# A change to a kernel

A Trainium2 kernel in Tile for eight cores. Each change is traced through the code before it is run; then its result is given, and at the end why.

## The inputs

From the reference program:

~~~python
D_MODEL = 1024
BATCH = 1
SEQ = 1024
DEPTH = 1
D_MIX = D_MODEL
D_CONV = D_MIX // 2
CONV_GROUPS = 8
CONV_GROUP_DIM = D_CONV // CONV_GROUPS
CONV_WIDTH = 3
GDN_HEADS = 4
GDN_HEAD_DIM = (D_MIX - D_CONV) // GDN_HEADS
GDN_WIDTH = GDN_HEADS * GDN_HEAD_DIM
GDN_CONV_WIDTH = 4
GDN_CHUNK = 64
D_FF = 2816
NORM_EPS = 1e-6
D_IN_PROJ = 3 * D_CONV + 4 * GDN_WIDTH + 2 * GDN_HEADS
kernel_name = 'hybrid_conv_gdn_macaron'
_drawn_inputs = setup_float32
def setup_float32(seed: int = 0) -> dict:
    key = jax.random.key(0)
    ks = jax.random.split(key, 20)
    nrm = lambda k_, shape, fan_in: jax.random.normal(k_, shape, jnp.float32) * (fan_in ** -0.5)
    gain = lambda k_, shape: 1.0 + 0.05 * jax.random.normal(k_, shape, jnp.float32)
    L = DEPTH
    return {
        'x': jax.random.normal(ks[0], (BATCH, SEQ, D_MODEL), jnp.float32),
        'ffn1_norm': gain(ks[1], (L, D_MODEL)),
        'ffn1_w_in': nrm(ks[2], (L, D_MODEL, 2 * D_FF), D_MODEL),
        'ffn1_w_out': nrm(ks[3], (L, D_FF, D_MODEL), D_FF),
        'mix_norm': gain(ks[4], (L, D_MODEL)),
        'w_mix_in': nrm(ks[5], (L, D_MODEL, D_IN_PROJ), D_MODEL),
        'conv_short_w': nrm(ks[6], (L, CONV_WIDTH, D_CONV), CONV_WIDTH),
        'conv_out_norm': gain(ks[7], (L, D_CONV)),
        'gdn_conv_w': nrm(ks[8], (L, GDN_CONV_WIDTH, 3 * GDN_WIDTH), GDN_CONV_WIDTH),
        'gdn_A_log': jnp.log(jax.random.uniform(ks[9], (L, GDN_HEADS), jnp.float32, 1.0, 16.0)),
        'gdn_dt_bias': 1.0 + 0.1 * jax.random.normal(ks[10], (L, GDN_HEADS), jnp.float32),
        'gdn_out_norm': gain(ks[11], (L, GDN_HEAD_DIM)),
        'w_mix_out': nrm(ks[12], (L, D_MIX, D_MODEL), D_MIX),
        'ffn2_norm': gain(ks[13], (L, D_MODEL)),
        'ffn2_w_in': nrm(ks[14], (L, D_MODEL, 2 * D_FF), D_MODEL),
        'ffn2_w_out': nrm(ks[15], (L, D_FF, D_MODEL), D_FF),
        'final_norm': gain(ks[16], (D_MODEL,)),
    }
def setup_float32(seed=0):
    import zlib
    import numpy as np
    out = dict(_drawn_inputs(seed))
    spreads = {}
    factors = {'gdn_A_log': 3.363, 'gdn_dt_bias': 8.0, 'gdn_out_norm': 3.82, 'ffn2_norm': 3.404}
    for name, (base, spread) in spreads.items():
        noise = np.random.default_rng([zlib.crc32(name.encode()), seed]).standard_normal(out[name].shape)
        drawn = base * np.exp(spread * noise) if base else spread * noise
        out[name] = __import__('jax').numpy.asarray(drawn.astype(out[name].dtype))
    for name, factor in factors.items():
        out[name] = (out[name] * factor).astype(out[name].dtype)
    return out
def setup_inputs():
    return {k: jnp.asarray(v).astype(jnp.bfloat16) for k, v in setup_float32(0).items()}
~~~

## The kernel

This version passes the check below.

~~~python
import numpy as np
from concourse import mybir, bass
from concourse.masks import make_identity
from concourse.replica_groups import logical_to_physical_core_id, get_dma_mask_from_physical
from concourse.libnrt import PhysicalAddress
BF = mybir.dt.bfloat16
F32 = mybir.dt.float32
AF = mybir.ActivationFunctionType
OP = mybir.AluOpType
G8 = [list(range(8))]
POOL = mybir.EngineType.Pool
D = 1024
KD = 8
FH = 1408
NM = 11
H = 64
HL = 3
TH = H + HL
EPS = 1e-6
BIG = 1e30
def input_shard_spec():
    return {
        "ffn1_w_out": (None, "hbm", None),
        "ffn2_w_out": (None, "hbm", None),
    }
def _tables():
    i = np.arange(128)
    p, f = i[:, None], i[None, :]
    b8, b32, b64 = (p // 8 == f // 8), (p // 32 == f // 32), (p // 64 == f // 64)
    low = f < p
    tabs = [
        low & b8,
        low & b32 & ~b8,
        low & b64 & ~b32,
        (p <= f) & b64,
        np.where(low & b64, 0.0, BIG),
        np.where((p <= f) & b64, 0.0, -BIG),
        b64,
    ]
    return np.concatenate([np.asarray(t, np.float32) for t in tabs], axis=1)
def _peer_of(arm, rank):
    mine = arm.logical % 8
    phys = logical_to_physical_core_id(arm.logical - mine + rank, arm.node_id_4) % 128
    pa = PhysicalAddress.from_phys(phys, node_id=arm.node_id_4)
    return pa, get_dma_mask_from_physical(arm.pa.phys % 128, phys)
def _pair_send(tc, cc, dst, src, sem):
    for arm in tc.SwitchCoreId([POOL], n=128):
        pa, mask = _peer_of(arm, (arm.logical % 8) ^ 1)
        cc.remote_dma(dst, src, remote_sem=sem, pid=pa.pnc, routing_id=pa.rid, dma_engine_mask=mask)
        cc.wait_inc(sem, bin(mask).count("1"), acquire=[dst])
class _Plan:
    def __init__(self):
        self.clk = {"PE": 0.0, "V": 0.0, "S": 0.0}
        self.flags = {}
        self.cur = None
    def issue(self, eng, cols):
        cost = {"PE": max(0.034, cols * 0.00052), "V": 0.07 + cols * 0.00104, "S": 0.07 + cols * 0.00095}[eng]
        c = self.cur
        t = self.clk[eng]
        if c is not None:
            t = max(t, c.dep if eng == "PE" else max(c.dep, c.pe + 0.1), c.last.get(eng, 0.0))
        t += cost
        self.clk[eng] = t
        if c is not None:
            if eng == "PE":
                c.pe = t
            else:
                c.last[eng] = t + 0.1
            c.fin = max(c.fin, t)
    def mark(self, name):
        self.flags[name] = (self.cur.fin if self.cur is not None else 0.0) + 0.12
    def until(self, *names):
        while not all(n in self.flags for n in names):
            yield "blocked"
        if self.cur is not None:
            self.cur.dep = max([self.cur.dep] + [self.flags[n] for n in names])
            yield "dep"
    def run(self, *gens):
        live = [_Stream(g) for g in gens]
        while live:
            now = self.clk["PE"] + 0.05
            order = [s for s in live if s.dep <= now] + sorted((s for s in live if s.dep > now), key=lambda s: s.dep)
            for s in order:
                r = s.step(self)
                if r == "done":
                    live.remove(s)
                if r != "blocked":
                    break
            else:
                raise AssertionError("every stream is blocked")
class _Stream:
    def __init__(self, gen):
        self.gen, self.dep, self.pe, self.fin, self.last = gen, 0.0, 0.0, 0.0, {}
    def step(self, plan):
        plan.cur = self
        self.pe = self.fin = self.dep
        self.last = {}
        try:
            r = next(self.gen)
        except StopIteration:
            r = "done"
        plan.cur = None
        if r is None:
            self.dep = self.fin + 0.12
        elif isinstance(r, float):
            self.dep = self.fin + r
        return r
class _Timed:
    def __init__(self, eng, plan, name):
        self._e, self._p, self._n = eng, plan, name
    def __getattr__(self, attr):
        f = getattr(self._e, attr)
        if not callable(f):
            return f
        def call(*args, **kw):
            o = kw.get("out", args[0] if args else None)
            shape = getattr(o, "shape", None)
            if shape is not None and len(shape) > 1:
                self._p.issue(self._n, int(np.prod([int(v) for v in shape[1:]])))
            return f(*args, **kw)
        return call
def kernel(tc, ins, outs):
    nc = tc.nc
    out = outs[0]
    P, SP = nc.gpsimd, nc.sync
    plan = _Plan()
    V, S, PE = (_Timed(e, plan, n) for e, n in ((nc.vector, "V"), (nc.scalar, "S"), (nc.tensor, "PE")))
    tabs = _tables()
    tab_d = nc.inline_tensor(tabs, name="tabs")
    mk = np.ones((8, 12), np.float32)
    mk[0, 0:3] = 0.0
    mk[1, 6:9] = 0.0
    mask_d = nc.inline_tensor(mk, name="halo_mask")
    pid = nc.partition_id()
    hb_ = pid % 2
    peer = (pid + 9 - 2 * hb_) % 8
    with (
        tc.tile_pool(name="c", bufs=1) as cp,
        tc.tile_pool(name="w", bufs=1) as wp,
        tc.tile_pool(name="t", bufs=1) as tp,
        tc.tile_pool(name="mm", bufs=4, space=bass.MemoryType.PSUM) as pmm,
        tc.tile_pool(name="gd", bufs=1, space=bass.MemoryType.PSUM) as pgd,
    ):
        def mmt(shape, dt=F32):
            return pmm.tile(list(shape), dt, tag="mm", name="mm")
        def view(t, off, shape):
            n = int(np.prod(shape[1:]))
            t = t[:, off:off + n]
            return t.rearrange("p (a b) -> p a b", a=shape[1]) if len(shape) == 3 else t
        def gdt(a, *shapes, dt=F32):
            w = 512 if dt == F32 else 1024
            vs = [view(pgd.tile([128, w], dt, tag=f"gd{a}", name="gd", bufs=2), 0, sh) for sh in shapes]
            return vs if len(vs) > 1 else vs[0]
        two = range(2)
        recv1 = [cp.tile([128, KD, TH], BF, name=f"recv1{i}") for i in two]
        recv2 = [cp.tile([128, KD, H], BF, name=f"recv2{i}") for i in two]
        xx2 = [cp.tile([128, 2, KD, H], BF, name=f"xx2{i}") for i in two]
        recva = [cp.tile([128, 8, 192], BF, name=f"recva{i}") for i in two]
        recvs = [cp.tile([128, 8, 64], BF, name=f"recvs{i}") for i in two]
        ogs = cp.tile([128, 8, 512], BF, name="ogs")
        ogd = nc.dram_tensor("ogd", [8, 128, 512], BF)
        S.preload_act_table_set("natural_log_exp_and_others")
        shared = [recv1[i][:] for i in two] + [recv2[i][:] for i in two] + [xx2[i][:, 1] for i in two]
        shared += [recva[i][:] for i in two] + [recvs[i][:] for i in two] + [ogs[:], ogd[:, :, :]]
        with tc.collective(replica_groups=G8, shared_outs=shared, sems=12) as cc:
            era = tc.tile_pool(name="e1", bufs=1)
            ep = era.__enter__()
            x = ins["x"]
            xo = ep.tile([128, D], BF, name="xo")
            xp = ep.tile([128, D], BF, name="xp")
            xh = ep.tile([12, D], BF, name="xh")
            hm = cp.tile([12, 1], F32, name="hm")
            SP.dma_start(out=xo[0:64, :], in_=x[0, bass.ds(pid * H, H), :])
            SP.dma_start(out=xo[64:128, :], in_=x[0, bass.ds(pid * H + 512, H), :])
            SP.dma_start(out=xp[0:64, :], in_=x[0, bass.ds(peer * H, H), :])
            SP.dma_start(out=xp[64:128, :], in_=x[0, bass.ds(peer * H + 512, H), :])
            for i, c in enumerate((pid, peer)):
                S.dma_start(out=xh[6 * i:6 * i + 3, :], in_=x[0, bass.ds((c * H + (1024 - HL)) % 1024, HL), :])
                S.dma_start(out=xh[6 * i + 3:6 * i + 6, :], in_=x[0, bass.ds(c * H + (512 - HL), HL), :])
            S.dma_start(out=hm[:], in_=mask_d[bass.ds(pid, 1), :].rearrange("a b -> b a"))
            identt = cp.tile([128, 128], BF, name="identt")
            make_identity(nc, identt[:])
            ident = identt[:]
            rows = cp.tile([97, 128], BF, name="rows")
            r0 = 0
            for nm, n in (("ffn1_norm", 8), ("mix_norm", 8), ("ffn2_norm", 8), ("final_norm", 8),
                          ("conv_out_norm", 4), ("gdn_out_norm", 1), ("conv_short_w", 12), ("gdn_conv_w", 48)):
                src = ins[nm]
                while len(src.shape) > 1:
                    src = src[0] if src.shape[0] == 1 else src.flatten()
                P.dma_start(out=rows[r0:r0 + n, :], in_=src.rearrange("(a b) -> a b", b=128))
                r0 += n
            ald = cp.tile([128, 8], BF, name="ald")
            P.dma_start(out=ald[:, 0:4], in_=ins["gdn_A_log"][0:1, :].to_broadcast([128, 4]))
            P.dma_start(out=ald[:, 4:8], in_=ins["gdn_dt_bias"][0:1, :].to_broadcast([128, 4]))
            wba = cp.tile([128, KD, 8], BF, name="wba")
            wmi = ins["w_mix_in"][0].rearrange("(k p) n -> p k n", p=128)
            issued = []
            def ring():
                return wp.tile([128, 4096], BF, name="wblk", tag="wblk", bufs=10)
            def wdma(o, i):
                d = SP.dma_start(out=o, in_=i)
                if len(issued) >= 3:
                    tc.add_manual_dep(d.ins, issued[-3].ins.name,
                                      mybir.DependencyInfo(mybir.DependencyClass.Sync, mybir.DependencyReason.DATA), reason="")
                issued.append(d)
            def load_cols(src, w):
                t = ring()
                views = []
                for c in range(0, w, 256):
                    n = min(256, w - c)
                    v = t[:, c * 8:(c + n) * 8].rearrange("p (k n) -> p k n", k=8)
                    wdma(v, src[:, :, bass.ds(c, n)])
                    views.append(v)
                return lambda m, k: views[m // 2][:, k, (m % 2) * 128:(m % 2) * 128 + 128]
            def load_in(name):
                wi = ins[name + "_w_in"][0].rearrange("(k p) n -> p k n", p=128)
                res = []
                for c0, w in ((0, 512), (512, 512), (1024, 384)):
                    ga = load_cols(wi[:, :, bass.ds(hb_ * FH + c0, w)], w)
                    ua = load_cols(wi[:, :, bass.ds(hb_ * FH + (2816 + c0), w)], w)
                    res.append((ga, ua))
                return res
            def load_rows(src, nk):
                ts = []
                for k0 in range(0, nk, 4):
                    n = min(4, nk - k0)
                    t = ring()[:, 0:n * D].rearrange("p (k n) -> p k n", k=n)
                    for a in range(0, n, 2):
                        b = min(n, a + 2)
                        wdma(t[:, a:b], src[:, k0 + a:k0 + b])
                    ts.append(t)
                return lambda k, d: ts[k // 4][:, k % 4, d * 128:(d + 1) * 128]
            def load_out(name):
                return load_rows(ins[name + "_w_out"][0].rearrange("(m p) n -> p m n", p=128), NM)
            wmix = {}
            def load_mix(nm, c0):
                wmix[nm] = load_cols(wmi[:, :, c0:c0 + 512], 512)
            f1i = load_in("ffn1")
            tabA = ep.tile([128, 384], F32, name="tabA")
            tab = cp.tile([128, 512], F32, name="tab")
            S.dma_start(out=tabA[:], in_=tab_d[:, 0:384])
            S.dma_start(out=tab[:], in_=tab_d[:, 384:896])
            S.dma_start(out=wba[:], in_=wmi[:, :, 3584:3592])
            f1o = load_out("ffn1")
            load_mix("k", 2048)
            load_mix("v", 2560)
            load_mix("q", 1536)
            load_mix("cc", 512)
            load_mix("ch", 1024)
            onesd = cp.tile([128, 128], BF, name="onesd")
            ones1 = cp.tile([128, 128], BF, name="ones1")
            onesq = cp.tile([128, 128], BF, name="onesq")
            onesv = cp.tile([128, 128], BF, name="onesv")
            onesf = cp.tile([128, 128], F32, name="onesf")
            eps1 = cp.tile([128, 1], F32, name="eps1")
            epsq = cp.tile([128, 1], F32, name="epsq")
            V.memset(eps1[:], EPS)
            V.memset(onesd[:], 1.0 / D)
            V.memset(ones1[:], 1.0)
            V.memset(onesq[:], 128.0)
            V.memset(onesv[:], 1.0 / 128)
            V.memset(onesf[:], 1.0)
            V.memset(epsq[:], 128.0 * EPS)
            def rms_pow(out_, in_, eps, scale=1.0):
                n = in_.shape[0]
                S.activation(out_, in_, AF.Ln, bias=(epsq if eps > 2 * EPS else eps1)[:n], scale=scale)
                S.activation(out_, out_, AF.Exp, scale=-0.5)
            def sigmoid(dst, tmp, x):
                S.activation(tmp, x, AF.Exp, scale=-1.0)
                S.activation(tmp, tmp, AF.Ln, bias=1.0)
                S.activation(dst, tmp, AF.Exp, scale=-1.0)
            xnT = ep.tile([128, KD, 4, TH], BF, name="xnT")
            vec = cp.tile([128, 97], F32, name="vec")
            g_f1, g_mx, g_f2, g_fin = (vec[:, i * 8:(i + 1) * 8] for i in range(4))
            g_cv, g_gd = vec[:, 32:36], vec[:, 36:37]
            def x_norm(src, n, nm, eng):
                xn = ep.tile([128, D], BF, name="xn", bufs=3)
                ss = ep.tile([128, 1], F32, name="ss", bufs=3)
                if eng == "s":
                    S.activation(xn[:n], src[:n], AF.Square, accum_out=ss[:n])
                else:
                    V.scalar_tensor_tensor(out=xn[:n], in0=src[:n], scalar=1.0, in1=src[:n], op0=OP.mult, op1=OP.mult,
                                           accum_out=ss[:n])
                rs = ep.tile([128, 1], F32, name="rs", bufs=3)
                rms_pow(rs[:n], ss[:n], EPS, scale=1.0 / D)
                V.tensor_scalar(out=xn[:n], in0=src[:n], scalar1=rs[:n], scalar2=None, op0=OP.mult)
                ps = mmt((128, KD, n), BF)
                for k in range(KD):
                    PE.transpose(ps[:, k, :], xn[:n, k * 128:(k + 1) * 128], ident[:n, :n])
                return ps
            po_ = x_norm(xo, 128, "o", "s")
            vps = gdt(0, (128, 97), dt=BF)
            PE.transpose(vps[:], rows[:], ident[0:97, 0:97])
            V.tensor_copy(vec[:], vps[:])
            g4 = g_f1.unsqueeze(2).unsqueeze(3)
            def x_evac(ps, s):
                V.tensor_tensor(out=xnT[:, :, s:s + 2, HL:], in0=ps[:].rearrange("p k (a b) -> p k a b", a=2),
                                in1=g4.to_broadcast([128, KD, 2, H]), op=OP.mult)
            x_evac(po_, 0)
            V.tensor_scalar(out=xh[:], in0=xh[:], scalar1=hm[:], scalar2=None, op0=OP.mult)
            ph_ = x_norm(xh, 12, "h", "s")
            V.tensor_tensor(out=xnT[:, :, :, 0:HL], in0=ph_[:].rearrange("p k (a b) -> p k a b", a=4),
                            in1=g4.to_broadcast([128, KD, 4, HL]), op=OP.mult)
            x_evac(x_norm(xp, 128, "p", "v"), 2)
            def phase1(pool, fi, n, rhs, h):
                for m in range(NM):
                    ga, ua = fi[m // 4]
                    pg, pu = mmt((128, n)), mmt((128, n))
                    for w, ps in ((ga, pg), (ua, pu)):
                        for k in range(KD):
                            PE.matmul(ps[:], lhsT=w(m % 4, k), rhs=rhs(k), start=k == 0, stop=k == KD - 1)
                    sg = pool.tile([128, n], F32, name="sg", bufs=2)
                    sigmoid(sg[:], sg[:], pg[:])
                    V.tensor_tensor(out=sg[:], in0=pg[:], in1=sg[:], op=OP.mult)
                    V.tensor_tensor(out=h(m), in0=pu[:], in1=sg[:], op=OP.mult)
            def phase2(fo, h, n, sink):
                for dd in range(2):
                    ps = mmt((128, 4, n))
                    for d in range(4):
                        for m in range(NM):
                            PE.matmul(ps[:, d, :], lhsT=fo(m, dd * 4 + d), rhs=h(m), start=m == 0, stop=m == NM - 1)
                    sink(slice(dd * 4, dd * 4 + 4), ps)
            h1 = tp.tile([128, NM, 4 * TH], BF, name="hid", tag="hid", bufs=1)
            phase1(ep, f1i, 4 * TH, lambda k: xnT[:, k, :, :].rearrange("p a b -> p (a b)"), lambda m: h1[:, m, :])
            load_mix("cb", 0)
            load_mix("z", 3072)
            wmo = load_rows(ins["w_mix_out"][0].rearrange("(k p) n -> p k n", p=128), 8)
            tabb = cp.tile([128, 512], BF, name="tabb")
            V.tensor_copy(tabb[:, 0:384], tabA[:])
            V.tensor_copy(tabb[:, 384:512], tab[:, 384:512])
            tb = lambda i: tabb[:, min(i, 3) * 128:min(i, 3) * 128 + 128]
            tf = lambda i: tab[:, (i - 3) * 128:(i - 2) * 128]
            diag = cp.tile([128, 60, 128], BF, name="diag")
            P.tensor_tensor(out=diag[:], in0=ident.unsqueeze(1).to_broadcast([128, 60, 128]),
                            in1=vec[:, 37:97].unsqueeze(2).to_broadcast([128, 60, 128]), op=OP.mult)
            xT = cp.tile([128, KD, 2, TH], BF, name="xT")
            for src, n in ((xo, 128), (xh, 12)):
                ps = mmt((128, KD, n), BF)
                for k in range(KD):
                    PE.transpose(ps[:, k, :], src[:n, k * 128:(k + 1) * 128], ident[:n, :n])
                if n == 128:
                    V.tensor_copy(xT[:, :, :, HL:], ps[:].rearrange("p k (a b) -> p k a b", a=2))
                else:
                    V.tensor_copy(xT[:, :, :, 0:HL], ps[:, :, 0:6].rearrange("p k (a b) -> p k a b", a=2))
            adp = cp.tile([128, 2, 2], F32, name="adp")
            ald4 = ald[:].rearrange("p (c j h) -> p c j h", c=2, j=2)
            V.tensor_copy(adp[0:64], ald4[0:64, :, :, 0])
            V.tensor_copy(adp[64:128], ald4[64:128, :, :, 1])
            ea = cp.tile([128, 2], F32, name="ea")
            S.activation(ea[:], adp[:, 0, :], AF.Exp)
            seg = lambda s: (lambda m: h1[:, m, s * TH:(s + 1) * TH])
            b2 = lambda a, n=128: a.unsqueeze(1).to_broadcast([128, 2, n])
            st = [dict() for _ in two]
            until, mark = plan.until, plan.mark
            def ffn1_peer(a):
                send = tp.tile([128, KD, TH], BF, name="send1", tag="send", bufs=2)
                phase2(f1o, seg(2 + a), TH, lambda sl, ps: S.activation(send[:, sl, :], ps[:], AF.Copy, scale=0.5))
                _pair_send(tc, cc, recv1[a][:], send[:], cc.sems[a])
                xr = tp.tile([128, KD, TH], F32, name="xr", tag="f2k", bufs=3)
                P.tensor_tensor(out=xr[:], in0=recv1[a][:], in1=xT[:, :, a, :], op=OP.add)
                st[a]["xr"] = xr
            def ffn1_own(a):
                q = st[a]
                xr = q["xr"]
                hr = tp.tile([128, KD, TH], F32, name="hr", bufs=2)
                hb = tp.tile([128, KD, TH], BF, name="hb", bufs=2)
                sq = tp.tile([128, KD, TH], BF, name="sq", tag="sq", bufs=2)
                q.update(hr=hr, hb=hb, sq=sq)
                h = seg(a)
                for dd in two:
                    ps = mmt((128, 4, TH))
                    sl = slice(dd * 4, dd * 4 + 4)
                    for d in range(4):
                        for m in range(NM):
                            PE.matmul(ps[:, d, :], lhsT=f1o(m, dd * 4 + d), rhs=h(m), start=m == 0, stop=m == NM - 1)
                        if d < 3:
                            yield "free"
                    V.scalar_tensor_tensor(out=hr[:, sl, :], in0=ps[:], scalar=0.5, in1=xr[:, sl, :], op0=OP.mult, op1=OP.add)
                    S.activation(sq[:, sl, :], hr[:, sl, :], AF.Square)
                    V.tensor_tensor(out=hb[:, sl, :], in0=hr[:, sl, :], in1=g_mx[:, sl].unsqueeze(2).to_broadcast([128, 4, TH]), op=OP.mult)
                    yield "free"
            def rstd(a):
                q = st[a]
                sq, hb = q["sq"], q["hb"]
                ps = mmt((128, 128))
                for k in range(KD):
                    PE.matmul(ps[:, 0:TH], lhsT=onesd[:], rhs=sq[:, k, :], start=k == 0, stop=k == KD - 1)
                for hs in (slice(0, 64), slice(64, 128)):
                    for k in range(KD):
                        PE.matmul(ps[hs, 88:89], lhsT=sq[:, k, HL:], rhs=onesd[:, 0:1], start=k == 0, stop=k == KD - 1)
                    for k in range(KD):
                        PE.matmul(ps[hs, 80:88], lhsT=hb[:, k, HL:], rhs=wba[:, k, :], start=k == 0, stop=k == KD - 1)
                rb = tp.tile([128, TH], F32, name="rb", bufs=2)
                rms_pow(rb[:], ps[:, 0:TH], EPS)
                rt = tp.tile([128, 1], F32, name="rt", bufs=2)
                rms_pow(rt[:], ps[:, 88:89], EPS)
                ba = tp.tile([128, 2, 2], F32, name="ba", bufs=2)
                ps4 = ps[:, 80:88].rearrange("p (c j h) -> p c j h", c=2, j=2)
                V.tensor_scalar(out=ba[0:64], in0=ps4[0:64, :, :, 0], scalar1=rt[0:64], scalar2=None, op0=OP.mult)
                V.tensor_scalar(out=ba[64:128], in0=ps4[64:128, :, :, 1], scalar1=rt[64:128], scalar2=None, op0=OP.mult)
                q["rb"] = rb
                q["ba"] = ba
            def uproj(a, nm):
                hb, rb = st[a]["hb"], st[a]["rb"]
                dst = gp.tile([128, 4, TH], BF, name=f"u{nm}", tag="u", bufs=6)
                ps = mmt((128, 4, TH))
                for j in range(4):
                    for k in range(KD):
                        PE.matmul(ps[:, j, :], lhsT=wmix[nm](j, k), rhs=hb[:, k, :], start=k == 0, stop=k == KD - 1)
                    if j < 3:
                        yield "free"
                V.tensor_tensor(out=dst[:], in0=ps[:], in1=rb[:].unsqueeze(1).to_broadcast([128, 4, TH]), op=OP.mult)
                st[a]["u" + nm] = dst
                mark(f"{nm}{a}")
                yield "free"
            def gate(a):
                q = st[a]
                ba = q["ba"]
                t2 = lambda nm, w=2: gp.tile([128, w], F32, name=nm, bufs=2)
                sp, y, g = t2("sp"), t2("y"), t2("g")
                V.tensor_tensor(out=y[:], in0=ba[:, 1, :], in1=adp[:, 1, :], op=OP.add)
                V.scalar_tensor_tensor(out=sp[:], in0=y[:], scalar=-1.0, in1=y[:], op0=OP.mult, op1=OP.min)
                bexp, beta, nbeta = t2("bexp"), t2("beta"), t2("nbeta")
                S.activation(bexp[:], ba[:, 0, :], AF.Exp, scale=-1.0)
                S.activation(sp[:], sp[:], AF.Exp)
                S.activation(sp[:], sp[:], AF.Ln, bias=1.0)
                yield
                V.tensor_scalar(out=bexp[:], in0=bexp[:], scalar1=1.0, scalar2=None, op0=OP.add)
                V.reciprocal(beta[:], bexp[:])
                V.tensor_scalar(out=nbeta[:], in0=beta[:], scalar1=-1.0, scalar2=None, op0=OP.mult)
                V.scalar_tensor_tensor(out=sp[:], in0=y[:], scalar=0.0, in1=sp[:], op0=OP.max, op1=OP.add)
                V.scalar_tensor_tensor(out=g[:], in0=sp[:], scalar=-1.0, in1=ea[:], op0=OP.mult, op1=OP.mult)
                gm = gp.tile([128, 2, 2], F32, name="gm", bufs=2)
                V.memset(gm[:], 0.0)
                V.tensor_copy(gm[0:64, :, 0], g[0:64, :])
                V.tensor_copy(gm[64:128, :, 1], g[64:128, :])
                elm = gp.tile([128, 2, 2], F32, name="elm", bufs=2)
                V.memset(elm[:], 0.0)
                yield
                rowg = gdt(a, (128, 2, 128))
                gcp = gdt(a, (128, 8))
                PE.matmul(gcp[:, 0:2], lhsT=tf(3), rhs=g[:], start=True, stop=True)
                PE.matmul(gcp[:, 2:4], lhsT=tf(6), rhs=g[:], start=True, stop=True)
                PE.matmul(gcp[:, 4:8], lhsT=onesf[:], rhs=gm[:].rearrange("p a b -> p (a b)"), start=True, stop=True)
                for j in two:
                    PE.matmul(rowg[:, j, :], lhsT=g[:, j:j + 1].to_broadcast([128, 128]), rhs=tf(3), start=True, stop=True)
                gc, ngc = t2("gc", 4), t2("ngc")
                gl = t2("gl", 4)
                V.tensor_copy(gc[:], gcp[:, 0:4])
                S.activation(gl[:], gcp[:, 4:8], AF.Exp)
                eg, bg, el = t2("eg"), t2("bg"), t2("el")
                V.tensor_scalar(out=ngc[:], in0=gc[:, 0:2], scalar1=-1.0, scalar2=None, op0=OP.mult)
                V.tensor_tensor(out=el[:], in0=gc[:, 2:4], in1=gc[:, 0:2], op=OP.subtract)
                d1 = gp.tile([128, 2, 128], F32, name="d1", tag=f"f1k{a}", bufs=3)
                d3 = gp.tile([128, 2, 128], F32, name="d3", tag=f"f1k{a}", bufs=3)
                V.tensor_tensor(out=d1[:], in0=rowg[:], in1=b2(tf(4)), op=OP.add)
                V.tensor_tensor(out=d3[:], in0=rowg[:], in1=b2(tf(5)), op=OP.add)
                erow = gp.tile([128, 2, 128], BF, name="erow", bufs=2)
                S.activation(erow[:], rowg[:], AF.Exp)
                yield
                e1 = gp.tile([128, 2, 128], BF, name="e1", bufs=2)
                e3 = gp.tile([128, 2, 128], BF, name="e3", bufs=2)
                for j in two:
                    S.activation(e1[:, j, :], d1[:, j, :], AF.Exp, scale=-1.0, bias=gc[:, j:j + 1])
                q.update(beta=beta, nbeta=nbeta, e1=e1)
                mark(f"e1{a}")
                yield
                S.activation(eg[:], gc[:, 0:2], AF.Exp)
                S.activation(elm[0:64, :, 0], el[0:64, :], AF.Exp)
                S.activation(elm[64:128, :, 1], el[64:128, :], AF.Exp)
                V.tensor_tensor(out=bg[:], in0=eg[:], in1=beta[:], op=OP.mult)
                yield
                for j in two:
                    S.activation(e3[:, j, :], d3[:, j, :], AF.Exp, bias=ngc[:, j:j + 1])
                q.update(bg=bg, elm=elm, gl=gl, e3=e3, erow=erow)
                mark(f"gate{a}")
            def qkv(a, nm, grp):
                yield from until(f"{nm}{a}")
                u = st[a]["u" + nm]
                ps = mmt((128, 4, H))
                for j in range(4):
                    for tap in range(4):
                        PE.matmul(ps[:, j, :], lhsT=diag[:, 12 + tap * 12 + grp * 4 + j, :], rhs=u[:, j, tap:tap + H],
                                  start=tap == 0, stop=tap == 3)
                s = gp.tile([128, 4, H], BF, name="s_" + nm, tag="s", bufs=5)
                e = gp.tile([128, 4, H], F32, name="se", tag=f"f1k{a}", bufs=3)
                sigmoid(e[:], e[:], ps[:])
                yield
                V.tensor_tensor(out=s[:], in0=ps[:], in1=e[:], op=OP.mult)
                st[a]["s" + nm] = s
                mark(f"s{nm}{a}")
            def l2n(a, nm, ones, eps):
                s = st[a]["s" + nm]
                q2 = gp.tile([128, 4, H], BF, name="q2", tag="tmp", bufs=2)
                V.tensor_tensor(out=q2[:], in0=s[:], in1=s[:], op=OP.mult)
                yield
                ps = mmt((128, 4, H))
                PE.matmul(ps[:], lhsT=ones[:], rhs=q2[:], start=True, stop=True)
                rn = gp.tile([128, 4, H], F32, name="rn", tag=f"f1k{a}", bufs=3)
                rms_pow(rn[:], ps[:], eps)
                yield
                o = gp.tile([128, 2, 128], BF, name="n_" + nm, bufs=2)
                V.tensor_tensor(out=o[:], in0=s[:].rearrange("p (j h) t -> p j (h t)", j=2),
                                in1=rn[:].rearrange("p (j h) t -> p j (h t)", j=2), op=OP.mult)
                st[a]["n" + nm] = o
                yield
            def gdn(a):
                q = st[a]
                m8, m32, m64 = tb(0), tb(1), tb(2)
                yield from qkv(a, "k", 1)
                yield from l2n(a, "k", ones1, EPS)
                kn = q["nk"]
                pk = gdt(a, (128, 2, 128))
                for j in two:
                    PE.matmul(pk[:, j, :], lhsT=kn[:, j, :], rhs=kn[:, j, :], start=True, stop=True)
                yield from until(f"e1{a}")
                ct = lambda nm: gp.tile([128, 2, 128], BF, name=nm, tag=f"ch{a}", bufs=7)
                NL = ct("NL")
                for j in two:
                    V.scalar_tensor_tensor(out=NL[:, j, :], in0=pk[:, j, :], scalar=q["nbeta"][:, j:j + 1], in1=q["e1"][:, j, :],
                                           op0=OP.mult, op1=OP.mult)
                N0 = ct("N0")
                C32 = gp.tile([128, 2, 128], BF, name="C32", bufs=2)
                C64 = gp.tile([128, 2, 128], BF, name="C64", bufs=2)
                V.tensor_tensor(out=N0[:], in0=NL[:], in1=b2(m8), op=OP.mult)
                yield
                tps = gdt(a, (128, 2, 128), dt=BF)
                for j in two:
                    PE.transpose(tps[:, j, :], N0[:, j, :], ident)
                N0T, A0, A0T = ct("N0T"), ct("A0"), ct("A0T")
                S.copy(N0T[:], tps[:])
                V.tensor_tensor(out=A0[:], in0=N0[:], in1=b2(ident), op=OP.add)
                V.tensor_tensor(out=A0T[:], in0=tps[:], in1=b2(ident), op=OP.add)
                V.tensor_tensor(out=C32[:], in0=NL[:], in1=b2(m32), op=OP.mult)
                V.tensor_tensor(out=C64[:], in0=NL[:], in1=b2(m64), op=OP.mult)
                yield
                def chain(*steps):
                    res = []
                    for i, (nm, l, r, add) in enumerate(steps):
                        ps = gdt(a, (128, 2, 128))
                        for j in two:
                            if add is not None and i == 1:
                                PE.matmul(ps[:, j, :], lhsT=ident, rhs=add[:, j, :], start=True, stop=False)
                            PE.matmul(ps[:, j, :], lhsT=l[:, j, :], rhs=r[:, j, :], start=add is None or i == 0, stop=True)
                        o = ct(nm)
                        if i == 1:
                            S.copy(o[:], ps)
                        elif add is not None:
                            V.tensor_tensor(out=o[:], in0=ps, in1=add[:], op=OP.add)
                        else:
                            V.tensor_copy(o[:], ps)
                        res.append(o)
                    return res
                N2T, N2 = chain(("N2T", N0, N0T, None), ("N2", N0T, N0, None))
                yield
                Q1, Q1T = chain(("Q1", N2T, A0, A0), ("Q1T", A0, N2T, A0T))
                N4T, = chain(("N4T", N2, N2T, None))
                yield
                T8T, T8 = chain(("T8T", Q1, N4T, Q1T), ("T8", N4T, Q1, Q1))
                yield
                MT, M = chain(("MT", C32, T8T, None), ("M", T8T, C32, None))
                yield
                Y, YT = chain(("Y", MT, T8, T8), ("YT", T8, MT, T8T))
                M2T, = chain(("M2T", M, MT, None))
                yield
                T32T, = chain(("T32T", Y, M2T, YT))
                yield from until(f"sv{a}", f"gate{a}")
                sv = q["sv"]
                rt_ = lambda nm: gp.tile([128, 2, 256], BF, name=nm, tag=f"r{a}", bufs=3)
                R = rt_("R")
                kps = gdt(a, (128, 2, 128), dt=BF)
                for j in two:
                    PE.transpose(kps[:, j, :], kn[:, j, :], ident)
                kd = gp.tile([128, 2, 2, 128], BF, name="kd", bufs=2)
                for j in two:
                    V.tensor_scalar(out=R[:, j, 128:], in0=kps[:, j, :], scalar1=q["bg"][:, j:j + 1], scalar2=None, op0=OP.mult)
                vps = gdt(a, (128, 2, 128), dt=BF)
                for j in two:
                    PE.transpose(vps[:, j, :], sv[:, 2 * j:2 * j + 2, :].rearrange("p a b -> p (a b)"), ident)
                for j in two:
                    S.activation(R[:, j, 0:128], vps[:, j, :], AF.Copy, scale=q["beta"][:, j:j + 1])
                yield
                for j in two:
                    for hh in two:
                        S.activation(kd[:, j, hh, :], kps[:, j, :], AF.Copy, scale=q["elm"][:, j, hh:hh + 1])
                MFT, = chain(("MFT", C64, T32T, None))
                def rhs_step(nm, l, r, add):
                    o = rt_(nm)
                    for j in two:
                        ps = gdt(a, (128, 256))
                        if add is not None and j == 1:
                            PE.matmul(ps[:], lhsT=ident, rhs=add[:, j, :], start=True, stop=False)
                        PE.matmul(ps[:], lhsT=l[:, j, :], rhs=r[:, j, :], start=add is None or j == 0, stop=True)
                        if j == 1:
                            S.copy(o[:, j, :], ps[:])
                        elif add is not None:
                            V.tensor_tensor(out=o[:, j, :], in0=ps[:], in1=add[:, j, :], op=OP.add)
                        else:
                            V.tensor_copy(o[:, j, :], ps[:])
                    return o
                X0 = rhs_step("X0", T32T, R, None)
                yield
                X = rhs_step("X", MFT, X0, X0)
                q["X"] = X
                mark(f"X{a}")
                yield
                sa = gp.tile([128, 4, 2, 192], BF, name="sa", bufs=1)
                for j in two:
                    pa_, pb_ = gdt(a, (128, 2, 128), (128, 2, 128))
                    PE.matmul(pa_[:], lhsT=X[:, j, 128:], rhs=kd[:, j], start=True, stop=True)
                    for hh in two:
                        PE.matmul(pb_[:, hh, :], lhsT=kd[:, j, hh, :], rhs=X[:, j, 0:128], start=True, stop=True)
                    for hh in two:
                        h = 2 * j + hh
                        V.scalar_tensor_tensor(out=sa[:, h, 0, 0:128], in0=ident, scalar=q["gl"][:, h:h + 1], in1=pa_[:, hh, :],
                                               op0=OP.mult, op1=OP.subtract)
                    S.copy(sa[:, 2 * j:2 * j + 2, :, 128:192], pb_[:].rearrange("p h (a b) -> p h a b", a=2))
                    V.tensor_copy(sa[:, 2 * j:2 * j + 2, 1, 0:128], sa[:, 2 * j:2 * j + 2, 0, 0:128])
                n = cc.remote_dma_broadcast_einops(recva[a][:], sa[:].rearrange("p a b f -> p (a b) f"), remote_sem=cc.sems[2 + a],
                                                   rearrange="R p S f -> S p R f")
                cc.wait_inc(cc.sems[2 + a], n, acquire=[recva[a][:]])
                mark(f"sa{a}")
            def scan(a):
                stt = gp.tile([128, 8, 64], BF, name="stt", bufs=1)
                if a == 0:
                    V.memset(stt[:, 0, :], 0.0)
                    V.tensor_copy(stt[:, 1, :], recva[0][:, 0, 128:192])
                else:
                    V.tensor_copy(stt[:, 0, :], carry[:])
                yield
                for r in range(1 - a, 8 - a):
                    ps = gdt(a, (128, 64))
                    PE.matmul(ps[:], lhsT=recva[a][:, r, 0:128], rhs=stt[:, r, :], start=True, stop=True)
                    V.tensor_tensor(out=stt[:, r + 1, :] if r < 7 else carry[:], in0=ps[:], in1=recva[a][:, r, 128:192], op=OP.add)
                    if r == 6:
                        n = cc.remote_dma_broadcast_einops(recvs[a][:], stt[:], remote_sem=cc.sems[4 + a], rearrange="R p S f -> S p R f")
                        cc.wait_inc(cc.sems[4 + a], n, acquire=[recvs[a][:]])
                    yield
            def attn(a):
                q = st[a]
                yield from qkv(a, "q", 0)
                yield from l2n(a, "q", onesq, 128.0 * EPS)
                kn, qn = q["nk"], q["nq"]
                pq = mmt((128, 2, 128))
                for j in two:
                    PE.matmul(pq[:, j, :], lhsT=kn[:, j, :], rhs=qn[:, j, :], start=True, stop=True)
                atT, qd, qe = (gp.tile([128, 2, 128], BF, name=nm, bufs=2) for nm in ("atT", "qd", "qe"))
                yield from until(f"gate{a}")
                V.tensor_tensor(out=atT[:], in0=pq[:], in1=q["e3"][:], op=OP.mult)
                V.tensor_tensor(out=qd[:], in0=qn[:], in1=q["erow"][:], op=OP.mult)
                yield
                yield from until(f"X{a}")
                X = q["X"]
                pw = mmt((128, 2, 128))
                for j in two:
                    PE.matmul(pw[:, j, :], lhsT=X[:, j, 128:], rhs=atT[:, j, :], start=True, stop=True)
                V.tensor_tensor(out=qe[:], in0=qd[:], in1=pw[:], op=OP.subtract)
                q.update(atT=atT, qe=qe)
                mark(f"attn{a}")
            def short_conv(a):
                q = st[a]
                yT = tp.tile([128, 8, H], BF, name="yT", bufs=2)
                f1 = lambda nm: gp.tile([128, 4, H], F32, name=nm, tag=f"f1k{a}", bufs=3)
                yield from until(f"cc{a}", f"ch{a}")
                V.tensor_tensor(out=q["ucc"][:], in0=q["ucc"][:], in1=q["uch"][:], op=OP.mult)
                yield
                yield from until(f"cb{a}")
                pc = mmt((128, 4, H))
                for j in range(4):
                    for tap in range(3):
                        PE.matmul(pc[:, j, :], lhsT=diag[:, tap * 4 + j, :], rhs=q["ucc"][:, j, 1 + tap:1 + tap + H],
                                  start=tap == 0, stop=tap == 2)
                yc = f1("yc")
                V.tensor_tensor(out=yc[:], in0=pc[:], in1=q["ucb"][:, :, HL:], op=OP.mult)
                yield
                y2 = gp.tile([128, 4, H], BF, name="y2", tag="tmp", bufs=2)
                S.activation(y2[:], yc[:], AF.Square)
                yield
                ps = mmt((128, 4, H))
                PE.matmul(ps[:], lhsT=tb(6), rhs=y2[:], start=True, stop=True)
                rc = f1("rc")
                rms_pow(rc[:], ps[:], EPS, scale=1.0 / 64)
                yield
                V.tensor_tensor(out=rc[:], in0=rc[:], in1=g_cv.unsqueeze(2).to_broadcast([128, 4, H]), op=OP.mult)
                V.tensor_tensor(out=yT[:, 0:4, :], in0=yc[:], in1=rc[:], op=OP.mult)
                q["yT"] = yT
                yield from until(f"z{a}")
                ze = f1("ze")
                sigmoid(ze[:], ze[:], q["uz"][:, :, HL:])
                yield
                zs = gp.tile([128, 4, H], BF, name="zs", bufs=2)
                V.scalar_tensor_tensor(out=zs[:], in0=q["uz"][:, :, HL:], scalar=g_gd, in1=ze[:], op0=OP.mult, op1=OP.mult)
                q["zs"] = zs
                mark(f"conv{a}")
            def mix_out(a):
                q = st[a]
                yield from until(f"conv{a}", f"attn{a}")
                yT, X, atT, qe, zs = (q[n] for n in ("yT", "X", "atT", "qe", "zs"))
                po = gdt(a, (128, 2, 128))
                S4 = recvs[a][:].rearrange("p (h a) f -> p h (a f)", a=2)
                for j in two:
                    PE.matmul(po[:, j, :], lhsT=X[:, j, 0:128], rhs=atT[:, j, :], start=True, stop=False)
                    for hh in two:
                        sl = slice(hh * 64, hh * 64 + 64)
                        PE.matmul(po[:, j, sl], lhsT=S4[:, 2 * j + hh, :], rhs=qe[:, j, sl], start=False, stop=hh == 1)
                o2 = gp.tile([128, 2, 128], BF, name="o2", tag="tmp", bufs=2)
                S.activation(o2[:], po[:], AF.Square)
                f1 = lambda nm: gp.tile([128, 2, 128], F32, name=nm, tag=f"f1k{a}", bufs=3)
                ogt = f1("ogt")
                v4 = lambda t: t[:].rearrange("p (j h) t -> p j (h t)", j=2)
                V.tensor_tensor(out=ogt[:], in0=po[:], in1=v4(zs), op=OP.mult)
                yield
                ps = gdt(a, (128, 2, 128))
                PE.matmul(ps[:], lhsT=onesv[:], rhs=o2[:], start=True, stop=True)
                ro = f1("ro")
                rms_pow(ro[:], ps[:], EPS)
                yield
                V.tensor_tensor(out=yT[:, 4:8, :].rearrange("p (j h) t -> p j (h t)", j=2), in0=ogt[:], in1=ro[:], op=OP.mult)
                yield
                h2 = q["hr"][:, :, HL:]
                sq2 = tp.tile([128, KD, H], BF, name="sq2", tag="sq", bufs=2)
                hg = tp.tile([128, KD, H], F32, name="hg", tag="f2k", bufs=3)
                for dd in two:
                    ps = gdt(a, (128, 4, H))
                    for d in range(4):
                        for k in range(KD):
                            PE.matmul(ps[:, d, :], lhsT=wmo(k, dd * 4 + d), rhs=yT[:, k, :], start=k == 0, stop=k == KD - 1)
                    sl = slice(dd * 4, dd * 4 + 4)
                    V.tensor_tensor(out=h2[:, sl, :], in0=ps[:], in1=h2[:, sl, :], op=OP.add)
                    S.activation(sq2[:, sl, :], h2[:, sl, :], AF.Square)
                    yield
                V.tensor_tensor(out=hg[:], in0=h2, in1=g_f2.unsqueeze(2).to_broadcast([128, KD, H]), op=OP.mult)
                yield from colnorm(a, sq2, hg, xx2[a][:, 0])
                q["h2"] = h2
                _pair_send(tc, cc, xx2[a][:, 1], xx2[a][:, 0], cc.sems[6 + a])
                mark(f"mix{a}")
            def colnorm(a, sqt, hg, dst):
                ps = gdt(a, (128, H))
                for k in range(KD):
                    PE.matmul(ps[:], lhsT=onesd[:], rhs=sqt[:, k, :], start=k == 0, stop=k == KD - 1)
                r = tp.tile([128, H], F32, name="r2", bufs=2)
                rms_pow(r[:], ps[:], EPS)
                yield
                c4 = lambda t: t.rearrange("p (c k) t -> p c k t", c=2)
                if len(dst.shape) == 3:
                    dst = c4(dst)
                V.tensor_tensor(out=dst, in0=c4(hg[:]), in1=r[:].unsqueeze(1).unsqueeze(1).to_broadcast([128, 2, 4, H]), op=OP.mult)
                yield
            def ffn2_in(a):
                if a == 0:
                    st[0]["hid2"] = tp.tile([128, 2, NM, 2, H], BF, name="hid2", tag="hid", bufs=1)
                hid = st[0]["hid2"][:, a]
                for m in range(NM):
                    ga, ua = f2i[m // 4]
                    pg, pu = mmt((128, 2, H)), mmt((128, 2, H))
                    for w, ps in ((ga, pg), (ua, pu)):
                        for k in range(KD):
                            PE.matmul(ps[:], lhsT=w(m % 4, k), rhs=xx2[a][:, :, k, :], start=k == 0, stop=k == KD - 1)
                    sg = tp.tile([128, 2, H], F32, name="sg2", bufs=3)
                    sigmoid(sg[:], sg[:], pg[:])
                    V.tensor_tensor(out=sg[:], in0=pg[:], in1=sg[:], op=OP.mult)
                    V.tensor_tensor(out=hid[:, m], in0=pu[:], in1=sg[:], op=OP.mult)
                    yield "free"
                st[a]["hid"] = hid
            def ffn2_peer(a):
                hid = st[a]["hid"]
                send = tp.tile([128, KD, H], BF, name="send2", tag="send", bufs=2)
                phase2(f2o, lambda m: hid[:, m, 1, :], H, lambda sl, ps: S.activation(send[:, sl, :], ps[:], AF.Copy, scale=0.5))
                _pair_send(tc, cc, recv2[a][:], send[:], cc.sems[8 + a])
                h2r = tp.tile([128, KD, H], F32, name="h2r", tag="f2k", bufs=3)
                P.tensor_tensor(out=h2r[:], in0=recv2[a][:], in1=st[a]["h2"], op=OP.add)
                st[a]["h2r"] = h2r
            def ffn2_own(a):
                hid, h2r = st[a]["hid"], st[a]["h2r"]
                sq3 = tp.tile([128, KD, H], BF, name="sq3", tag="sq", bufs=2)
                def sink(sl, ps):
                    V.scalar_tensor_tensor(out=h2r[:, sl, :], in0=ps[:], scalar=0.5, in1=h2r[:, sl, :], op0=OP.mult, op1=OP.add)
                    S.activation(sq3[:, sl, :], h2r[:, sl, :], AF.Square)
                    V.tensor_tensor(out=h2r[:, sl, :], in0=h2r[:, sl, :], in1=g_fin[:, sl].unsqueeze(2).to_broadcast([128, 4, H]), op=OP.mult)
                phase2(f2o, lambda m: hid[:, m, 0, :], H, sink)
                yield
                oT = tp.tile([128, 4, 2, H], BF, name="oT", bufs=1)
                yield from colnorm(a, sq3, h2r, oT[:].rearrange("p k c t -> p c k t"))
                ps = gdt(a, (128, 4, 128), dt=BF)
                for k in range(4):
                    PE.transpose(ps[:, k, :], oT[:, k].rearrange("p c t -> p (c t)"), ident)
                ot = tp.tile([128, 512], BF, name="ot", bufs=1)
                V.tensor_copy(ot[:].rearrange("p (a b) -> p a b", a=4), ps[:])
                og, pat = (ogd[:, :, :], "R p f -> S R p f") if a == 0 else (ogs[:], "R p f -> S p R f")
                n = cc.remote_dma_broadcast_einops(og, ot[:], remote_sem=cc.sems[10 + a], repeat=pat)
                cc.wait_inc(cc.sems[10 + a], n, acquire=[og])
                mark(f"og{a}")
            def store(a):
                for c in two:
                    ov = out[0, a * 512:(a + 1) * 512, c * 512:(c + 1) * 512]
                    eng = SP if c == 0 else S
                    if a == 0:
                        eng.dma_start(out=ov.rearrange("(r t) f -> r t f", t=H), in_=ogd[:, c * 64:(c + 1) * 64, :])
                    else:
                        eng.dma_start(out=ov.rearrange("(r t) f -> t r f", t=H), in_=ogs[c * 64:(c + 1) * 64])
            def half_stream(a):
                yield from gdn(a)
                yield 3.0
                yield from scan(a)
                yield 2.6
                yield from mix_out(a)
            def fill():
                yield from ffn1_own(1)
                yield from uproj(0, "v")
                rstd(1)
                mark("rstd1")
                yield "free"
                yield from uproj(1, "k")
                mark("kb")
                yield from uproj(0, "q")
                yield from uproj(1, "v")
                yield from uproj(1, "q")
                for a in two:
                    for nm in ("cc", "ch", "cb", "z"):
                        yield from uproj(a, nm)
                yield from until("mix0")
                yield 2.5
                yield from ffn2_in(0)
            def late(a, flag, g_):
                yield from until(flag)
                yield from g_
            era.__exit__(None, None, None)
            gpool = tc.tile_pool(name="g", bufs=1, reuse_waits="tile")
            gp = gpool.__enter__()
            carry = gp.tile([128, 64], BF, name="carry")
            f2i = load_in("ffn2")
            f2o = load_out("ffn2")
            ET = mybir.EngineType
            with tc.manual_schedule(engines={ET.PE, ET.DVE, ET.Activation, ET.Pool}):
                ffn1_peer(0)
                ffn1_peer(1)
                plan.run(ffn1_own(0))
                rstd(0)
                plan.run(uproj(0, "k"))
                plan.run(half_stream(0), gate(0), late(0, "sk0", qkv(0, "v", 2)),
                         late(1, "kb", half_stream(1)), late(1, "rstd1", gate(1)), late(1, "sk1", qkv(1, "v", 2)),
                         late(0, "q0", attn(0)), short_conv(0), late(1, "q1", attn(1)), short_conv(1), fill())
                plan.run(ffn2_in(1))
                ffn2_peer(0)
                ffn2_peer(1)
                plan.run(ffn2_own(0))
                plan.run(ffn2_own(1))
            store(0)
            store(1)
            gpool.__exit__(None, None, None)
~~~

## The check

Each version is built for the chip and then run in the instruction-level simulator with its race detector on. The run must end, and the outputs must be finite and agree with the reference within bounds. A version can fail by a data race, a semaphore race, a deadlock, NaN or inf, wrong values, a read of memory that it has not written, or a refusal by the build. The simulator fills memory that was never written with NaN and refuses most reads of bytes that still belong to an earlier tile. Tile gives a tile its slot at its first write; tiles of one tag take their slots in the order in which the code first writes them, while other ready work may be reordered; a deadlock over slots is found when the kernel is built.

## Change 1, to the kernel above

~~~diff
--- before.py
+++ after.py
@@ -79,7 +79,10 @@
         live = [_Stream(g) for g in gens]
         while live:
             now = self.clk["PE"] + 0.05
-            order = [s for s in live if s.dep <= now] + sorted((s for s in live if s.dep > now), key=lambda s: s.dep)
+            late = max(self.clk["V"], self.clk["S"]) > now + 0.2
+            ready = [s for s in live if s.dep <= now]
+            order = [s for s in ready if not late or s is live[0] or s.light]
+            order += sorted((s for s in live if s.dep > now), key=lambda s: s.dep) + [s for s in ready if s not in order]
             for s in order:
                 r = s.step(self)
                 if r == "done":
@@ -90,7 +93,7 @@
                 raise AssertionError("every stream is blocked")
 class _Stream:
     def __init__(self, gen):
-        self.gen, self.dep, self.pe, self.fin, self.last = gen, 0.0, 0.0, 0.0, {}
+        self.gen, self.light, self.dep, self.pe, self.fin, self.last = gen, False, 0.0, 0.0, 0.0, {}
     def step(self, plan):
         plan.cur = self
         self.pe = self.fin = self.dep
@@ -100,6 +103,8 @@
         except StopIteration:
             r = "done"
         plan.cur = None
+        if r != "blocked":
+            self.light = r == "free"
         if r is None:
             self.dep = self.fin + 0.12
         elif isinstance(r, float):
~~~

### Trace

1. Hunks in order.
 - `run`: adds a local `late` and splits ready streams. While `late` holds, only `live[0]` or a stream with `light` set keeps its early place. The other ready streams go behind those with a future `dep`.
 - `_Stream.__init__`: adds `light`, False at start.
 - `step`: sets `light` to `r == "free"` unless the step was blocked.
 - No operand, shape, semaphore or tag is edited. What moves is the code order inside `manual_schedule`, and so where the first writes in tags such as `mm`, `gd0/gd1`, `f1k0/f1k1`, `u`, `s` and `ch` stand among the reads.

2. Can a stream be lost, so that "every stream is blocked" is raised falsely? `order` holds the filtered ready streams, then all with `s.dep > now`, then `[s for s in ready if s not in order]`. Every live stream occurs once. `order` is completed before `live.remove(s)`, and a break follows removal. The local `late` is inside `run`, so it does not shadow the generator `late(a, flag, g_)`. Closed.

3. Does data still precede its use? Most cross-stream values pass through `st[a]` behind `until`: `u` behind `mark(f"{nm}{a}")`, `e1` behind `e1{a}`, `X` behind `X{a}`. Among the reads that need a closer look are these two; the first lacks a direct flag.
 - `attn` reads `q["nk"]` before its `until(f"gate{a}")`. Its start needs `q0`, while `nk` comes from `half_stream(0)`, which is `live[0]` and is favoured. For a=1, `nk` comes after `kb`; `v1`'s and `q1`'s projections lie between.
 - `gate(1)` waits for `rstd1`, set after `rstd(1)`.
 A missing key would be a Python KeyError, not a silent stale read.

4. First trips. After `uproj(0,"k")` the V clock is about 0.45 past PE, so `late` is true and nobody is light. `half_stream(0)` takes "dep"; it is then the only future stream and outranks the deferred `gate(0)` and `fill`. It runs `qkv` k, then `l2n`, then `pk`, and blocks on `e1`. Then `gate(0)` runs its steps. So `gate` now follows `pk`.

5. Do `pk`, `gcp` and `rowg` overfill `gd0`, which has `bufs=2`? `pk` stays until `NL`, which needs `e1`. `gcp` is written first and takes the second slot. `rowg` is the third and waits on `V.tensor_copy(gc[:], gcp[:, 0:4])` and `S.activation(gl[:], gcp[:, 4:8], AF.Exp)`. Neither depends on `rowg`, and each precedes the `rowg` readers on its queue. The slot frees and `rowg` proceeds. The later `tps` follows `NL` in code. Closed by those two lines.

6. `f1k0` has 3 slots. By step 4's order the k-side `se` and `rn` are read before `d1` and `d3` are written. Two are then live. Value stream v cannot start before `fill` emits `v0`. After the e1 step `d1` is gone; `d3` plus one `se` for v and one for q is three. Closed for the opening. Later `yc`, `rc`, an attention tile and a v tile could be four, but `cc`, `ch` and `cb` for half 0 come after both q projections in `fill`. The remaining overlap depends on the modelled clocks.

7. `mm` has 4 slots. Tiles held across yields are the `fill` accumulator, a `ps` in each open `qkv`, and `pq` up to `gate{a}`. A deferred `qkv` holds its tile longer, yet a deferred ready stream starts no new one. In step 4 k0's tile is released before `fill` begins. Later openings are paced by `fill`, about 1.1 µs per `uproj`, so `fill` plus two or three others is the usual load. Five is conceivable, not shown.

8. `u` has 6 slots and 14 tiles: k0 v0 k1 q0 v1 q1 cc0 ch0 cb0 z0 cc1 ch1 cb1 z1. Can the light `fill` outrun the readers? If slots are reused in order, tile 8 needs v0 read, tile 12 needs q1 read, and tile 14 needs `uch` of half 0 read by the V multiply in `short_conv(0)`. If that multiply came later on V than the write of z1, V would wait on itself. `fill` runs ahead only while V or S leads PE by over 0.25; each projection step of `fill` adds about 0.28 of PE time, so PE catches up in a few steps. Then the live order again puts v, attention and `short_conv` before `fill`. Six projections give about 6.7 µs of slack, against single backlogs near 1 µs. No certain overrun follows, though the margin is thinner.

9. `s` has 5 slots for 6 tiles; the sixth, q1, needs one of the earlier ones, and k0's is released after `n_k`. `hr`, `sq` and `f2k` keep their order. Remote sends use a semaphore each, `cc.sems[2 + a]` and so on, so reordering halves mixes no counts.

10. Weighing. Values, legality and semaphores are untouched. The only real danger is a slot cycle from the new order, which would be a deadlock at build; the riskiest is `u` or `mm` under a racing `fill`. The opening trips close, and `late` falling false restores consumers before `fill`. The forecast is a pass, with deadlock as the main alternative.

Verdict before the run: it passes the check (chance of passing: 63 in 100).

### Result

The version deadlocked.

~~~text
concourse.bass_interp.DeadlockException: Deadlock detected!
Tile ucb_2078 (needed by I-2123, InstTensorTensor from kernel.py::125) is waiting for a slot of tag 'u' of pool 'g' (bufs=6); all of that tag's slots are held by ucc_1941, uch_2007, uk_1779, uq_1818, uq_1906, uv_1860.
Tile gd_2146 (needed by I-2147, InstMatmult from kernel.py::125) is waiting for a slot of tag 'gd0' of pool 'gd' (bufs=2); all of that tag's slots are held by gd_2134, gd_2139.
Tile wblk_608 (needed by I-609, InstDMACopy from kernel.py::207) is waiting for a slot of tag 'wblk' (without tag= or offset=, a tile's tag is its name) of pool 'w' (bufs=10); all of that tag's slots are held by wblk_206, wblk_209, wblk_548, wblk_551, wblk_554, wblk_557, wblk_596, wblk_599, wblk_602, wblk_605.
If the tiles on a line above must be live at the same time, raise bufs= for their tag or give some of them another tag.
Core 0, ins I-610, InstDMACopy from kernel.py::207 deadlocked waiting for instruction I-609, InstDMACopy from kernel.py::207 to start in instruction I-610
Core 0, ins I-612, InstDMACopy from kernel.py::207 deadlocked waiting for instruction I-609, InstDMACopy from kernel.py::207 to start in instruction I-612
Core 0, ins I-618, InstDMACopy from kernel.py::207 deadlocked waiting for instruction I-615, InstDMACopy from concourse/kernel
~~~

## Trying a fix

Step 8 asks about tag `u` but closes it wrongly. Of the nine tiles up to `ucb_2078`, only k0 and v0 are free; k1, q0, v1, q1, cc0 and ch0 hold all six slots. I-2123, the multiply writing cb0, stops V. `gd_2134`, `gd_2139` and `gd_2146` fit the tiles of a three-product `chain` call: the third needs a V add behind I-2123, so PE stops at I-2147 before the missing `u` readers. `wblk_608` awaits weights that stopped PE has yet to use.

`s.light` lets `fill` open projection after projection, while the `order +=` line puts deferred readers behind even future streams. A repair must end the privilege at each projection, keep readers ahead of future streams, and order each slot reuse after its reader. This needs no more memory.

~~~diff
--- before.py
+++ after.py
@@ -83,5 +83,6 @@
             ready = [s for s in live if s.dep <= now]
             order = [s for s in ready if not late or s is live[0] or s.light]
-            order += sorted((s for s in live if s.dep > now), key=lambda s: s.dep) + [s for s in ready if s not in order]
+            order += [s for s in ready if s not in order]
+            order += sorted((s for s in live if s.dep > now), key=lambda s: s.dep)
             for s in order:
                 r = s.step(self)
@@ -419,5 +420,5 @@
                 st[a]["u" + nm] = dst
                 mark(f"{nm}{a}")
-                yield "free"
+                yield "dep"
             def gate(a):
                 q = st[a]
@@ -822,6 +823,8 @@
                 yield from uproj(1, "v")
                 yield from uproj(1, "q")
+                freed = iter(("sk0", "sv0", "sk1", "sq0", "sv1", "sq1", "conv0", "conv0"))
                 for a in two:
                     for nm in ("cc", "ch", "cb", "z"):
+                        yield from until(next(freed))
                         yield from uproj(a, nm)
                 yield from until("mix0")
~~~

Tiles 7 to 12 of `u` each wait in code for one more q, k or v reader, and tiles 13 and 14 for `conv0`, so every reused slot has its reads issued earlier. No flag depends on a later projection. A started projection still goes first while V or S lags. The order still differs from the passing one, so `mm`, `f1k0` or `tmp` could overfill. That risk is smaller, since at most three light steps run together within a projection. Chance of passing: 73 in 100.

The patched version passed the check.

The pass confirms that the build no longer deadlocks; it was not run on a chip. The patch cures the fault but adds more order than needed: `cb` of half 1 waits for `conv0`, although the reads of `ucc` or `uch` would do. It gives up the light priority between projections, except at the start of v0 and k1, which follow a `yield "free"` in `ffn1_own` and in `fill`; `ffn1_own` and `ffn2_in` keep it. So "at most three light steps" is one short for v0 and k1, whose four steps can all run light. "A repair must" claims too much: the `freed` flags alone put every reuse in tag `u` after its reads, whatever the priorities. No hunk was tested alone. "three-product `chain` call": no call has more than two; these are two calls. "goes first": a ready `live[0]` precedes it.

## Why change 1 failed

The rule is that, with each engine held to code order by `tc.manual_schedule`, a slot's reuse is safe when the reads that free it stand earlier in the code. Nothing in `uproj` enforced this. Before the change, ready consumers stood ahead of `fill` in `live`, so they were normally issued before it opened another projection. The light priority removed that protection. V and PE then waited for each other.

On a chip. The build stops while the instructions are being ordered, so no program exists and nothing reaches a chip.

The trace in hindsight. Step 8 went wrong. It described a cycle of the right kind ("V would wait on itself"), though the real one also passes through PE and `gd0`, and then closed it with "PE catches up in a few steps" and "single backlogs near 1 µs". That treats the backlog as a single event. Under `late`, `half_stream(0)` remains eligible as `live[0]` and adds V and S work, while every `uproj` ends with an evacuation worth 0.349 on V. Step 4 already had V about 0.45 past PE after one projection, against a limit of 0.25.

Step 8 tried tiles 8, 12 and 14 but skipped tile 9, the first to need a read from a deferred stream other than v0's. Its 6.7 µs of slack counts PE time, but ready streams that stay deferred do not use that time. Step 10 repeats the error: it rests the forecast on `late` falling false soon enough to restore the consumers before `fill`.

Step 5 closed `gd0` for the opening only; later `gd0` tiles depend on V getting past the `u` wait. Step 7's `mm` worry does not appear in the message, and the patched version passes with the same four slots.

To carry over. When a scheduling change lets a producer stream run ahead of ready consumers, count its tiles per tag and find the first one past `bufs` that needs a deferred stream's read. Treat the backlog that triggers the deferral as renewed by every step still allowed, not as a single event.
